# A change to a kernel

A Trainium2 kernel in Tile. Each change is traced through the code before it is run; then its result is given, and at the end why.

## The inputs

From the reference program:

~~~python
D_MODEL = 1024
BATCH = 1
SEQ = 512
DEPTH = 1
DEC_BATCH = 8
DEC_SEQ = 1
PAST_LEN = 4096
PAGE_SIZE = 128
N_RET_HEADS = 4
RET_DK = 256
RET_DV = 512
RET_QK = N_RET_HEADS * RET_DK
RET_V = N_RET_HEADS * RET_DV
CHUNK = 128
ROPE_BASE = 10000.0
CONV_CH = D_MODEL
CONV_WIDTH = 31
CONV_STATE = CONV_WIDTH - 1
D_FF = -(-(8 * D_MODEL) // (3 * 256)) * 256
EPS = 1e-6
SPLITS = [RET_QK, RET_QK, RET_V, RET_V, CONV_CH, CONV_CH, D_MODEL, D_MODEL]
D_IN = sum(SPLITS)
SPLIT_IDX = [int(v) for v in np.cumsum(SPLITS)[:-1]]
kernel_name = "retention_conformer_parallel_decoder_step"
_first_inputs = setup_inputs
_narrow_inputs = setup_inputs
~~~

The reference program's inputs, by name, type and shape:

~~~text
x_prompt: float32 [1, 512, 1024]
x_sample: float32 [8, 1, 1024]
c_prompt: float32 [1, 1024]
c_sample: float32 [8, 1024]
state_ret: float32 [1, 8, 4, 256, 512]
state_conv: float32 [1, 8, 30, 1024]
w_in: float32 [1, 1024, 10240]
w_ada: float32 [1, 1024, 6144]
b_ada: float32 [1, 6144]
g_pre1: float32 [1, 1024]
g_post1: float32 [1, 1024]
g_pre2: float32 [1, 1024]
g_post2: float32 [1, 1024]
conv_w: float32 [1, 31, 1024]
conv_b: float32 [1, 1024]
conv_ln_g: float32 [1, 1024]
conv_ln_b: float32 [1, 1024]
w_conv_out: float32 [1, 1024, 1024]
ret_gn_g: float32 [1, 2048]
w_ret_out: float32 [1, 2048, 1024]
w_out: float32 [1, 1024, 1024]
w_ffn_gate: float32 [1, 1024, 2816]
w_ffn_up: float32 [1, 1024, 2816]
w_ffn_down: float32 [1, 2816, 1024]
~~~

## The kernel

This version passes the check below. Parts that the changes do not touch are left out, as marked.

~~~python
from collections import deque
import numpy as np
import concourse.bass as bass
import concourse.tile as tile
from concourse import mybir
F32 = mybir.dt.float32
F32R = mybir.dt.float32r
I32 = mybir.dt.int32
AF = mybir.ActivationFunctionType
ALU = mybir.AluOpType
AX = mybir.AxisListType
PSUM = bass.MemoryType.PSUM
DRAM = bass.MemoryType.DRAM
P = 128
D = 1024
KT = 8
L = 512
NB = 8
T = L + NB
# ... lines 20 to 23 left out
CW = 31
# ... lines 25 to 28 left out
EPS = 1e-6
# ... lines 30 to 34 left out
V_PRE1, V_POST1, V_PRE2, V_POST2, V_CB, V_LNG, V_LNB = (8 * i for i in range(7))
# ... lines 36 to 39 left out
V_COLS = 384
# ... lines 41 to 48 left out
class Item:
    after = None
    def __init__(self, pe, post=None, pieces=(), cost=0.0, pre=None):
        self.pe, self.post, self.pieces, self.cost, self.pre = pe, post, list(pieces), cost, pre
class Piece:
    def __init__(self, k, src, shape, split=True):
        self.k, self.src, self.shape, self.want_split = k, src, list(shape), split
        self.raw = self.hi = self.lo = None
    def load(self):
        self.raw = self.k.t4(self.shape)
        self.k.nc.sync.dma_start(self.raw, self.src)
    def split(self):
        if self.want_split:
            self.hi, self.lo = self.k.split(self.raw, self.shape, late=self.k.late_w)
            self.raw = None
class Ctx:
    def __init__(self, tc, pools):
        self.tc, self.nc = tc, tc.nc
        self.big, self.mid, self.small, self.acc, self.ps, self.dram = pools
# ... lines 68 to 70 left out
        self.hq, self.lq = deque(), deque()
        self.late, self.late_w = [], []
# ... lines 73 to 75 left out
    def t4(self, shape, dt=F32):
        return self._t(self.big, shape, dt, "T4")
    def t2(self, shape, dt=F32):
        return self._t(self.mid, shape, dt, "T2")
# ... lines 80 to 83 left out
    def pps(self):
        return self._t(self.ps, [P, 512], F32, "ps")
# ... lines 86 to 95 left out
    def add(self, out, a, b):
        self.tt(out, a, b, ALU.add)
    def sub(self, out, a, b):
        self.tt(out, a, b, ALU.subtract)
    def mul(self, out, a, b):
        self.tt(out, a, b, ALU.mult)
# ... lines 102 to 104 left out
    def ts(self, out, a, s1, s2, op0, op1=None):
        self.dve(out, rate=1.92, extra=60)
        if op1 is None:
            self.nc.vector.tensor_scalar(out, a, s1, None, op0=op0)
        else:
            self.nc.vector.tensor_scalar(out, a, s1, s2, op0=op0, op1=op1)
    def act(self, out, a, func, bias=None, scale=None):
        kw = {}
        if bias is not None:
            kw["bias"] = bias
        if scale is not None:
            kw["scale"] = scale
        self.nc.scalar.activation(out, a, func, **kw)
    def copy(self, out, a):
        self.nc.scalar.copy(out, a)
    def split(self, raw, shape, tiles=None, late=None):
        if tiles is None:
            tiles = (self.t4(shape, F32R), self.t4(shape, F32R))
        hi, lo = tiles
        self.copy(hi, raw)
        if late is None:
            late = self.late
        late.append(lambda: self.sub(lo, raw, hi.bitcast(F32)))
        return hi, lo
    def settle(self, q):
        while q:
            q.pop(0)()
    def rsqrt(self, m, alloc):
        i1 = alloc(I32)
        self.ts(i1, m.bitcast(I32), 1, None, ALU.logical_shift_right)
        y = alloc(F32)
        self.ts(y.bitcast(I32), i1, -1.0, MAGIC, ALU.mult, ALU.add)
        a = alloc(F32)
        for _ in range(3):
            self.mul(a, y, y)
# ... lines 140 to 150 stand in the diff
            self.ts(y.bitcast(I32), i1, -1.0, MAGIC, ALU.mult, ALU.add)
            b["m"], b["y"], b["a"] = m, y, self.t2([P, n])
        def it(last):
            def f():
                m, y, a = b["m"], b["y"], b["a"]
                self.mul(a, y, y)
                self.stt(a, a, -0.5, m, ALU.mult, ALU.mult)
                self.stt(y, a, 1.5, y, ALU.add, ALU.mult)
                if last:
                    out["r"] = y
            return f
        self.task(q, 800, f0)
        for i in range(3):
            self.task(q, 1100, it(i == 2))
    def mm(self, out, w, x, start, stop):
        self.nc.tensor.matmul(out, lhsT=w, rhs=x, start=start, stop=stop)
    def task(self, q, cost, fn, tag=None):
        q.append((cost, fn, tag))
    def flush(self, q, tag):
        while any(t[2] == tag for t in q):
            q.popleft()[1]()
    def background(self):
        while True:
            q = self.hq if self.hq else self.lq
# ... lines 175 to 177 left out
            self.settle(self.late)
    def run(self, items, dma_ahead, split_ahead):
# ... lines 180 to 188 left out
        for i, it in enumerate(items):
# ... lines 190 to 192 left out
            while j < len(items) and t < split_ahead:
                if tops[j]:
                    want = max(want, min(tops[j], top + 3))
                t += items[j].cost
# ... lines 197 to 201 left out
            while done < min(len(pieces), want):
                pieces[done].split()
# ... lines 204 to 206 left out
            if it.pre:
                it.pre()
                self.settle(self.late)
            it.pe()
            self.pe_t += it.cost
# ... lines 212 to 218 left out
            if self.late and not self.late_w and self.lq:
                self.lq.popleft()[1]()
            self.settle(self.late_w)
            self.settle(self.late)
def layer_body(tc, ins, outs):
    nc = tc.nc
    with tc.tile_pool(name="big", bufs=T4_BUFS) as big, tc.tile_pool(name="mid", bufs=T2_BUFS) as mid, \
            tc.tile_pool(name="small", bufs=1) as small, \
            tc.tile_pool(name="acc", bufs=2, space=PSUM) as acc, \
            tc.tile_pool(name="ps", bufs=4, space=PSUM) as ps, \
            tc.tile_pool(name="dram", bufs=1, space=DRAM) as dram, tc.manual_schedule():
        emit(Ctx(tc, (big, mid, small, acc, ps, dram)), ins, outs)
def halves(ap2d):
    return ap2d.rearrange("p (a b) -> p a b", a=2)
def emit(k, ins, outs):
    nc = k.nc
    mul, add, sub = k.mul, k.add, k.sub
    vec = k.sm([P, V_COLS], "vec")
    cst = k.sm([P, C_COLS], "cst")
    cT = k.sm([P, KT, 9], "cT")
    nc.scalar.dma_start(cT, ins["cT"])
    nc.gpsimd.dma_start(vec, ins["vec"])
# ... lines 241 to 245 left out
    X = []
    for p in range(4):
        x = k.t4([P, 2, T])
        nc.sync.dma_start(x, ins["xT"][:, 2 * p:2 * p + 2, :])
        X.append(x)
    cs32 = k.sm([P, KT, 9], "cs32")
    k.act(cs32, cT, AF.Silu)
    cs = k.sm([P, KT, 18], "cs", F32R)
    k.copy(cs[:, :, 0:9].bitcast(F32R), cs32)
    sub(cs[:, :, 9:18], cs32, cs[:, :, 0:9].bitcast(F32))
# ... lines 256 to 268 left out
        return Item(pe, post, cost=1800)
    def ada_item(blk, native=False):
        pcs = [Piece(k, ada_src(blk, i), [P, 2, 512], split=not native) for i in range(4)]
        box = {}
        def post():
            e = k.t2([P, 512])
            n = 9 if native else 18
            k.copy(e[:n, :], box["ps"][:n, :])
            box["e"] = e
        def step(i):
            def pe():
                if i == 0:
                    box["ps"] = k.pps()
                t = box["ps"]
                pc = pcs[i]
                for c in range(2):
                    kt = 2 * i + c
                    if native:
                        k.mm(t[:9, :], cs32[:, kt, :], pc.raw[:, c, :], kt == 0, kt == KT - 1)
                    else:
                        k.mm(t[:18, :], cs[:, kt, :], pc.hi[:, c, :], kt == 0, False)
                        k.mm(t[:18, :], cs[:, kt, :], pc.lo[:, c, :], False, kt == KT - 1)
            return Item(pe, post if i == 3 else None, [pcs[i]], 1720 if native else 870)
        return [step(i) for i in range(4)] + [ada_finish(blk, lambda: box["e"], 9 if native else 18)]
    def fold(t, n, out=None):
        o = out if out is not None else k.t2([P, n])
        add(o, t[:, 0, :], t[:, 1, :])
        return o
    def rms_scale(ps_ap, n):
        m = k.t2([P, n])
        k.ts(m, ps_ap, 1.0 / D, EPS, ALU.mult, ALU.add)
        return k.rsqrt(m, lambda dt: k.t2([P, n], dt))
    box = {}
    def x_stats():
        sq = []
        for p in range(4):
            s = k.t4([P, 2, T])
            k.act(s, X[p], AF.Square)
            sq.append(s)
            if p % 2:
                add(sq[p - 1], sq[p - 1], sq[p])
        add(sq[0], sq[0], sq[2])
        box["sum"] = fold(sq[0], T)
    def col_sum_pe(src, dst, scale_cost=0):
        def pe():
            t = k.pacc()
            box[dst] = t
            for a in range(2):
                k.mm(t[:, a, :HT], ones, box[src][:, a * HT:(a + 1) * HT], True, True)
        return pe
    def x_stats_post():
        t = box["xs"]
        m = k.t2([P, T])
        k.ts(halves(m), t[:, :, :HT], 1.0 / D, EPS, ALU.mult, ALU.add)
        box["r"] = k.rsqrt(m, lambda dt: k.t2([P, T], dt))
    AM = k.sm([P, KT, 9], "AM")
    def scale_of(dst, gcol, mcol):
        g = vec[:, gcol:gcol + 8].unsqueeze(2).to_broadcast([P, KT, 9])
        k.stt(dst, mod[:, mcol:mcol + 8, :], 1.0, g, ALU.add, ALU.mult)
    H = []
    def scale_x():
        scale_of(AM, V_PRE1, 8)
        r = box["r"]
        for p in range(4):
            xs = X[p][:, :, L:T]
            mul(xs, xs, AM[:, 2 * p:2 * p + 2, 1:9])
            for s in range(2):
                k.stt(X[p][:, s, 0:L], X[p][:, s, 0:L], AM[:, 2 * p + s, 0:1], r[:, 0:L], ALU.mult, ALU.mult)
            mul(xs, xs, r[:, L:T].unsqueeze(1).to_broadcast([P, 2, NB]))
    def shift_x(ps):
        def f():
            for p in ps:
                x = X[p]
                hi, lo = k.t4([P, 2, T], F32R), k.t4([P, 2, T], F32R)
                kt = 2 * p
                add(x[:, :, L:T], x[:, :, L:T], mod[:, kt:kt + 2, 1:9])
                for s in range(2):
                    k.act(hi[:, s, 0:L], x[:, s, 0:L], AF.Identity, bias=mod[:, kt + s, 0:1])
                k.copy(hi[:, :, L:T], x[:, :, L:T])
                for s in range(2):
                    k.stt(lo[:, s, 0:L], x[:, s, 0:L], mod[:, kt + s, 0:1], hi[:, s, 0:L].bitcast(F32), ALU.add,
                          ALU.subtract)
                sub(lo[:, :, L:T], x[:, :, L:T], hi[:, :, L:T].bitcast(F32))
                H.append((hi, lo))
        return f
    def xin(S, kt, a):
        hi, lo = S[kt // 2]
        c = slice(a * HT, (a + 1) * HT)
        return hi[:, kt % 2, c], lo[:, kt % 2, c]
    def gemm_pe(wsrc, n, S, holder, sides=(0, 1), lo=0, hi=None):
        def pe():
# ... lines 360 to 362 left out
            for kt in range(lo, n if hi is None else hi):
                wh, wl = wsrc(kt)
                for a in sides:
                    xh, xl = xin(S, kt, a)
                    k.mm(t[:, a, :HT], wh, xh, kt == 0, False)
                    k.mm(t[:, a, :HT], wh, xl, False, False)
                for a in sides:
                    xh, _ = xin(S, kt, a)
                    k.mm(t[:, a, :HT], wl, xh, False, kt == n - 1)
        return pe
    def gemm(src, S, post, n=KT, sides=(0, 1), piece=None):
        pc = piece or Piece(k, src, [P, n, P])
        holder = {}
        pe = gemm_pe(lambda kt: (pc.hi[:, kt, :], pc.lo[:, kt, :]), n, S, holder, sides)
        it = Item(pe, lambda: post(holder["t"]), [pc], n * 3 * 111 * len(sides))
        it.parts = lambda c: [Item(gemm_pe(lambda kt: (pc.hi[:, kt, :], pc.lo[:, kt, :]), n, S, holder, sides, a, b),
                                   it.post if b == n else None, [pc], (b - a) * 3 * 111 * len(sides))
                              for a, b in ((0, c), (c, n))]
        return it
    def win(col):
        return ins["w_in"][col]
# ... lines 384 to 390 stand in the diff
    ada[1][4].after = shift_x((2, 3))
    x_stats()
    scv = k.sm([P, KT, NB], "scv")
    glu = {}
    conv = {}
    def conv_state():
        h2 = [k.t4([P, 15, KT, NB]) for _ in range(2)]
        for i in range(2):
            nc.sync.dma_start(h2[i], ins["sconv"][:, 15 * i:15 * i + 15])
        w = vec[:, V_CW:V_CW + KT * CW].rearrange("p (k t) -> p t k", t=CW)
        red = k.sm([P, KT, NB], "cred")
        def go(i):
            def f():
                mul(h2[i], h2[i], w[:, 15 * i:15 * i + 15].unsqueeze(3).to_broadcast([P, 15, KT, NB]))
            return f
        def rd(i):
            def f():
                k.dve(h2[i])
                nc.vector.tensor_reduce(out=scv if i == 0 else red, in_=h2[i].rearrange("p t k b -> p k b t"),
                                        op=ALU.add, axis=AX.X)
                if i == 1:
                    add(scv, scv, red)
                    add(scv, scv, vec[:, V_CB:V_CB + 8].unsqueeze(2).to_broadcast([P, KT, NB]))
            return f
        for i in range(2):
            k.task(k.lq, 1100, go(i))
            k.task(k.lq, 1100, rd(i))
        nc.sync.dma_start(outs["conv_s"][:, 0:CS - 1], ins["sconv"][:, 1:CS])
    def conv_pair(p):
        def wcol(s, sh):
            c = V_CW + (2 * p + s) * CW + CS - sh
            return vec[:, c:c + 1]
        def first():
            conv[p] = k.t4([P, 2, T])
            c, g = conv[p], glu[p]
            for s in range(2):
                j = 2 * p + s
                k.ts(c[:, s, 0:L], g[:, s, 0:L], wcol(s, 0), vec[:, V_CB + j:V_CB + j + 1], ALU.mult, ALU.add)
                k.stt(c[:, s, L:T], g[:, s, L:T], wcol(s, 0), scv[:, j, :], ALU.mult, ALU.add)
        def tap(sh):
            def f():
                c, g = conv[p], glu[p]
                for s in range(2):
                    k.stt(c[:, s, sh:L], g[:, s, 0:L - sh], wcol(s, sh), c[:, s, sh:L], ALU.mult, ALU.add)
                if sh == CW - 1:
                    del glu[p]
# ... lines 437 to 443 stand in the diff
            g = k.t2([P, T])
            k.act(halves(g), pv(t), AF.Sigmoid)
            box["sig"] = g
        def post_u(t, j=j):
            if j == 5:
                nc.sync.dma_start(csn, ins["rope"])
            if j % 2 == 0:
                glu[j // 2] = k.t4([P, 2, T])
            g = glu[j // 2]
            mul(halves(g[:, j % 2, :]), pv(t), halves(box["sig"]))
            if j == 1:
                conv_state()
            if j % 2:
                conv_pair(j // 2)
                p = j // 2
                nc.gpsimd.dma_start(outs["conv_p"][:, 2 * p:2 * p + 2, :], g[:, :, L - CS:L])
                nc.gpsimd.dma_start(outs["conv_s"][:, CS - 1, 2 * p:2 * p + 2, :], g[:, :, L:T])
# ... lines 461 to 468 stand in the diff
    qk_rows = [k._t(k.dram, [NB, 2, DK], F32, f"rows{h}") for h in range(NH)]
    vsm = k.sm([P, NH, 4, NB], "vsm")
    retacc = {}
    hd = [dict() for _ in range(NH)]
    def head_kq(h):
        d = hd[h]
        res = []
        for nm, base in (("k", 8 + 2 * h), ("q", 2 * h)):
            def post0(t, nm=nm):
                raw = k.t4([P, 2, T])
                tb = k.t2([P, T])
                mul(halves(raw[:, 0, :]), pv(t), cos)
                mul(halves(tb), pv(t), sin)
                d[nm + "raw"], d[nm + "tb"] = raw, tb
            def post1(t, nm=nm):
                raw, tb = d[nm + "raw"], d[nm + "tb"]
                tcr = k.t2([P, T])
                mul(halves(tcr), pv(t), sin)
                mul(halves(raw[:, 1, :]), pv(t), cos)
                sub(raw[:, 0, :], raw[:, 0, :], tcr)
                add(raw[:, 1, :], raw[:, 1, :], tb)
                d[nm] = k.split(raw, [P, 2, T])
                if nm == "q":
                    pr = k.sm([P, 2, NB], "qkprod")
                    mul(pr, d["qraw"][:, :, L:T], d["kraw"][:, :, L:T])
# ... lines 494 to 499 left out
    def head_rows(h):
        d = hd[h]
        def pe():
            t, u = k.pps(), k.pps()
            d["rows_ps"], d["qk_ps"] = t, u
            for i, nm in enumerate(("qraw", "kraw")):
                for dt in range(2):
                    nc.tensor.transpose(t[:NB, i * DK + dt * P:i * DK + (dt + 1) * P], d[nm][:, dt, L:T], ident)
            k.mm(u[:, 0:NB], ones, d["qkp"], True, True)
        def post():
            r = k.t2([P, 512])
            k.copy(r[:NB, :], d["rows_ps"][:NB, :])
            nc.gpsimd.dma_start(qk_rows[h], r[:NB, :].rearrange("b (i d) -> b i d", i=2))
            q16 = k.sm([P, NB], "qk16")
            k.ts(q16, d["qk_ps"][:, 0:NB], 1.0 / 16.0, None, ALU.mult)
            d["qk16"] = q16
        return Item(pe, post, cost=900)
    def bcast_rows(h, i, g):
        t = k.t4([P, 4, DK])
        nc.gpsimd.dma_start(t, qk_rows[h][4 * g:4 * g + 4, i, :].unsqueeze(0).to_broadcast([P, 4, DK]))
        return t
    def sample_y0(h):
        d = hd[h]
        s0 = {}
        def load(b):
            if b % 4 == 0:
                d["qb", b // 4] = bcast_rows(h, 0, b // 4)
            s0[b] = k.t4([P, 4, DK])
            nc.gpsimd.dma_start(s0[b], ins["sret"][h, b])
        def go(b):
            def f():
                if b + 2 < NB:
                    load(b + 2)
                for vt in range(4):
                    junk = k.t2([P, DK])
                    k.dve_t += 345
                    nc.vector.tensor_tensor_reduce(out=junk, in0=s0[b][:, vt, :], in1=d["qb", b // 4][:, b % 4, :],
                                                   op0=ALU.mult, op1=ALU.add, scale=1.0, scalar=0.0,
                                                   accum_out=d["y0"][:, vt, b:b + 1])
                del s0[b]
            return f
        def total():
            t = k.sm([P, 4, NB], "sg_t")
            mul(t, vsm[:, h], d["qk16"].unsqueeze(1).to_broadcast([P, 4, NB]))
            y = k.sm([P, 4, NB], "sg_y")
            k.stt(y, d["y0"], GAMMA[h] / 16.0, t, ALU.mult, ALU.add)
            d["sy"] = y
# ... lines 547 to 550 left out
        def queue():
            for b in range(NB):
                k.task(k.hq, 1400, go(b))
            k.task(k.hq, 300, total, tag=f"y0_{h}")
        return Item(start), Item(queue)
    def vb(ap):
        return ap.rearrange("p v b -> p b v")
    def sample_gn1(h):
# ... lines 559 to 563 left out
        def post():
# ... lines 565 to 568 left out
            k.stt(d["sy"], red.unsqueeze(1).to_broadcast([P, 4, NB]), -1.0 / DV, d["sy"], ALU.mult, ALU.add)
            sq = k.sm([P, 4, NB], "sg_t")
            mul(sq, d["sy"], d["sy"])
            d["ssq"] = sq
        return Item(pe, post, cost=430, pre=lambda: k.flush(k.hq, f"y0_{h}"))
# ... lines 574 to 592 left out
        return Item(pe, post, cost=430)
# ... lines 594 to 624 left out
        return Item(pe, post, cost=900)
    def head_scores(h):
# ... lines 627 to 629 left out
        def pre():
# ... lines 631 to 657 left out
    def head_vt(h):
# ... lines 659 to 661 left out
        for jt in range(4):
# ... lines 663 to 668 left out
            def post(jt=jt):
# ... lines 670 to 672 left out
                k.split(d["v_ps"], None, (hi[:, jt % 2, :], lo[:, jt % 2, :]))
            res.append(Item(pe, post, cost=440))
        return res
    def head_g(h):
# ... lines 677 to 679 left out
        for vt in range(4):
            def post(t, vt=vt):
                if vt % 2 == 0:
                    d["g"][vt // 2] = k.t4([P, 2, T])
                k.act(halves(d["g"][vt // 2][:, vt % 2, :]), pv(t), AF.Silu)
            res.append(gemm(win(32 + 4 * h + vt), H, post))
        return res
    def head_y(h):
# ... lines 688 to 692 left out
        for it in range(4):
# ... lines 694 to 704 left out
            def post(it=it):
# ... lines 706 to 712 left out
                k.ts(m, mv[:, :, 1], EPS, None, ALU.add)
# ... lines 714 to 717 left out
                r = k.rsqrt(m, al)
                nb = k.sm([P, 4], "gn_b")
                k.stt(nb, mv[:, :, 0], -1.0, r, ALU.mult, ALU.mult)
                for i in range(4):
                    if i % 2 == 0:
                        d["y"][i // 2] = k.t4([P, 2, DV])
                    k.act(d["y"][i // 2][:, i % 2, :], d["y_ps"][i], AF.Identity, bias=nb[:, i:i + 1],
                          scale=r[:, i:i + 1])
            res.append(Item(pe, post, cost=3 * (it + 1) * 216))
        return res
    def head_state(h):
# ... lines 729 to 741 left out
        def post():
            s = k.t4([P, 2, DV])
            k.copy(s, d["st_ps"])
            nc.gpsimd.dma_start(outs["ret_p"][h].rearrange("t p v -> p t v"), s)
        return Item(pe, post, cost=5200)
    def head_yt(h):
# ... lines 748 to 750 left out
        for vt in range(4):
# ... lines 752 to 757 left out
            def post(vt=vt):
                g = d["g"][vt // 2]
                s = vt % 2
                gn = vec[:, V_GN + 4 * h + vt:V_GN + 4 * h + vt + 1]
                k.stt(g[:, s, 0:L], d["yt_ps"], gn, g[:, s, 0:L], ALU.mult, ALU.mult)
                mul(g[:, s, L:T], g[:, s, L:T], d["sy"][:, vt, :])
                if s == 1:
                    d["gated"].append(k.split(g, [P, 2, T]))
            res.append(Item(pe, post, cost=440))
        return res
    def head_out(h):
        d = hd[h]
        res = []
        for i in range(4):
            pc = Piece(k, ins["w_ret_out"][h, i], [P, 2, 4, P])
            for s in range(2):
                m = 2 * i + s
                holder = {}
                def pe(pc=pc, s=s, holder=holder):
                    gemm_pe(lambda kt: (pc.hi[:, s, kt, :], pc.lo[:, s, kt, :]), 4, d["gated"], holder)()
                def post(m=m, holder=holder):
                    if h == 0:
                        if m % 2 == 0:
                            retacc[m // 2] = k.t4([P, 2, T])
                        k.copy(halves(retacc[m // 2][:, m % 2, :]), pv(holder["t"]))
                    else:
                        r = halves(retacc[m // 2][:, m % 2, :])
# ... lines 785 to 849 stand in the diff
        for grp in zip(*seqs):
            for g in grp:
                out += g if isinstance(g, list) else [g]
        return out
    for h in range(NH):
        kq, vs, gs = head_kq(h), head_v(h), head_g(h)
        y0a, y0b = sample_y0(h)
        if h == 0:
            items += kq + vs[:1] + [head_rows(h), y0a] + vs[1:3] + [y0b] + vs[3:]
        else:
# ... lines 860 to 870 stand in the diff
    def state_unit(h, b):
        box2 = {}
        def go():
            s0, kb = box2["s0"], box["kb", h, b // 4]
            kv = k.t4([P, 4, DK])
            for vt in range(4):
                k.act(kv[:, vt, :], kb[:, b % 4, :], AF.Copy, scale=vsm[:, h, vt, b:b + 1])
            def fin():
                k.stt(s0, s0, GAMMA[h], kv, ALU.mult, ALU.add)
                nc.gpsimd.dma_start(outs["ret_s"][h, b], s0)
            k.late.append(fin)
        def load():
            if b % 4 == 0:
                box["kb", h, b // 4] = bcast_rows(h, 1, b // 4)
            box2["s0"] = k.t4([P, 4, DK])
            nc.gpsimd.dma_start(box2["s0"], ins["sret"][h, b])
        return load, go
    us = [state_unit(h, b) for h in range(NH) for b in range(NB)]
    ns = [0]
    def with_states(seq, limit, step=1):
        out = []
        start = ns[0]
        def state_item(i):
# ... lines 894 to 901 left out
            return Item(pe)
# ... lines 903 to 909 left out
    def gr_item(j):
        def post(t):
            if j % 2 == 0:
                sgr[j // 2] = k.t4([P, 2, T])
            k.act(halves(sgr[j // 2][:, j % 2, :]), pv(t), AF.Sigmoid)
        return gemm(win(64 + j), H, post)
    gr = [gr_item(j) for j in range(KT)]
    yt, ro = head_yt(3), head_out(3)
    seq = [gr[0], sample_gn1(3), gr[1], gr[2], sample_gn2(3), gr[3], yt[0], yt[1], gr[4], yt[2], yt[3], ln_mean(), gr[5]]
    seq += ro[:4] + [ln_var()] + ro[4:] + gr[6:]
# ... lines 920 to 922 left out
    for j in range(KT):
        def post_c(t, j=j):
            if j % 2 == 0:
                sgc[j // 2] = k.t4([P, 2, T])
            k.act(halves(sgc[j // 2][:, j % 2, :]), pv(t), AF.Sigmoid)
        def post_o(t, j=j):
            p, s = j // 2, j % 2
            mc = k.t2([P, T])
            mul(halves(mc), pv(t), halves(sgc[p][:, s, :]))
            r = retacc[p][:, s, :]
            mul(r, r, sgr[p][:, s, :])
            add(r, r, mc)
            if s == 1:
                MG.append(k.split(retacc[p], [P, 2, T]))
                del retacc[p], sgr[p], sgc[p]
        gcs.append(gemm(win(72 + j), H, post_c))
        it = gemm(ins["w_conv_out"][j], CO, post_o)
        if j == 0:
            it.pre = lambda: k.flush(k.lq, "co")
# ... lines 942 to 966 left out
    GT = k.sm([P, KT, 9], "GT")
    AM2 = k.sm([P, KT, 9], "AM2")
    def side(ap, a):
        return ap[..., a * HT:(a + 1) * HT]
    def sq_pair(key, src, a, p, s=None, later=None):
        if s in (None, 0):
            run2[key, a, p] = k.t2([P, 2, HT])
        q = run2[key, a, p]
        k.act(q if s is None else q[:, s, :], src, AF.Square)
        if s in (None, 1) and 0 < p < 3:
            def f():
                add(run2[key, a, 0], run2[key, a, 0], run2.pop((key, a, p)))
            (later or k.late.append)(f)
    def proj_post(store, key, m, sides, gain):
        def post(t):
# ... lines 982 to 984 left out
            for a in sides:
# ... lines 986 to 990 left out
                sq_pair(key, q, a, m // 2, m % 2,
                        later=lambda f: k.task(k.hq, 700, f, tag=f"{key}_{a}_{m}"))
# ... lines 993 to 1001 left out
    def sum_pe(key, a):
        def pe():
            t = k.pps()
            box["sp"] = t
            for i, p in enumerate((0, 3)):
                q = run2.pop((key, a, p))
                for s in range(2):
                    k.mm(t[:, :HT], ones, q[:, s, :], i + s == 0, i + s == 2)
        return pe
    H2 = []
    def post1(a):
        def post():
            b = {}
            def muls(p):
                def f():
                    if a == 1:
                        sample_gain(MX, GT, p)
                    t = side(MX[p], a)
                    mul(t, t, b["r"].unsqueeze(1).to_broadcast([P, 2, HT]))
                return f
            def adds(p, later):
                def f():
                    x = side(XR[p], a)
                    add(x, x, side(MX[p], a))
                    sq_pair("x1", x, a, p, later=later.append)
                return f
            k.rsqrt_tasks(k.hq, box["sp"][:, :HT], HT, b)
            later = []
# ... lines 1030 to 1036 left out
    def pre2(a):
        def post():
# ... lines 1039 to 1041 left out
                def f():
                    u = side(MX[p], a)
                    mul(u, side(XR[p], a), b["r"].unsqueeze(1).to_broadcast([P, 2, HT]))
                return f
            def parts(p):
                def f():
                    u = side(MX[p], a)
                    if a == 0:
                        H2.append((k.t4([P, 2, T], F32R), k.t4([P, 2, T], F32R)))
                    hi, lo = (side(q, a) for q in H2[p])
                    for s in range(2):
                        kt = 2 * p + s
                        k.act(hi[:, s, :n], u[:, s, :n], AF.Identity, bias=mod[:, 24 + kt, 0:1],
                              scale=AM2[:, kt, 0:1])
                    w = k.t2([P, 2, HT])
                    if a == 1:
                        mul(w[:, :, n:], u[:, :, n:], AM2[:, 2 * p:2 * p + 2, 1:9])
                    for s in range(2):
                        kt = 2 * p + s
                        k.ts(w[:, s, :n], u[:, s, :n], AM2[:, kt, 0:1], mod[:, 24 + kt, 0:1], ALU.mult, ALU.add)
                    if a == 1:
                        add(w[:, :, n:], w[:, :, n:], mod[:, 24 + 2 * p:26 + 2 * p, 1:9])
                        k.copy(hi[:, :, n:], w[:, :, n:])
                    b[p] = lambda: sub(lo, w, hi.bitcast(F32))
                return f
            k.rsqrt_tasks(k.hq, box["sp"][:, :HT], HT, b)
            k.task(k.hq, 700, muls(0))
            for p in range(4):
                if p < 3:
                    k.task(k.hq, 700, muls(p + 1))
                k.task(k.hq, 700, parts(p))
                if p:
                    k.task(k.hq, 700, lambda p=p: b[p - 1]())
            k.task(k.hq, 700, lambda: b[3](), tag=f"pre2_{a}")
        return post
    def gains():
        mul(GT, mod[:, 16:24, :], vec[:, V_POST1:V_POST1 + 8].unsqueeze(2).to_broadcast([P, KT, 9]))
        scale_of(AM2, V_PRE2, 32)
    load_it = Item(load_x, gains)
    wpc = [Piece(k, ins["w_out"][j], [P, KT, P]) for j in range(KT)]
    def wout(j, sides):
        return gemm(None, MG, proj_post(MX, "mix", j, sides, GT), sides=sides, piece=wpc[j])
    def hflush(tag):
        return lambda: k.flush(k.hq, tag)
    items.append(load_it)
    for j in range(KT):
        items.append(wout(j, (0,)))
    wb = [wout(j, (1,)) for j in range(KT)]
    items += wb[:1]
    items.append(Item(sum_pe("mix", 0), post1(0), cost=1740, pre=hflush("mix_0_5")))
    items += wb[1:6]
    items.append(Item(sum_pe("x1", 0), pre2(0), cost=1740, pre=hflush("post1_0")))
    items += wb[6:] + ada2[10][:1]
    items.append(Item(sum_pe("mix", 1), post1(1), cost=1740, pre=hflush("mix_1_5")))
# ... lines 1096 to 1098 left out
    def ffn(f, sides, pcs):
        def post_g(t):
            g = k.t2([P, T])
            if len(sides) == 2:
                k.act(halves(g), pv(t), AF.Silu)
            else:
                k.act(side(g, sides[0]), t[:, sides[0], :HT], AF.Silu)
            box["sg"] = g
        def post_u(t):
            p, s = f // 2, f % 2
            if p not in ACT:
                ACT[p] = (k.t4([P, 2, T], F32R), k.t4([P, 2, T], F32R))
            hi, lo = ACT[p]
            g = box["sg"]
            if len(sides) == 2:
                mul(halves(g), pv(t), halves(g))
                k.split(g, None, (hi[:, s, :], lo[:, s, :]))
            else:
                a = sides[0]
                mul(side(g, a), t[:, a, :HT], side(g, a))
                k.split(side(g, a), None, (side(hi[:, s, :], a), side(lo[:, s, :], a)))
        return [gemm(None, H2, post_g, sides=sides, piece=pcs[0]),
                gemm(None, H2, post_u, sides=sides, piece=pcs[1])]
    fpc = [(Piece(k, ins["w_gate"][f], [P, KT, P]), Piece(k, ins["w_up"][f], [P, KT, P])) for f in range(NF)]
    for f in range(NLAG):
        its = ffn(f, (0,), fpc[f])
        if f == 0:
            its[0].pre = hflush("pre2_0")
            its.insert(1, Item(sum_pe("x1", 1), pre2(1), cost=1740, pre=hflush("post1_1")))
# ... lines 1128 to 1130 left out
    for f in range(NLAG):
        its = ffn(f, (1,), fpc[f])
        if f == 0:
            its[0].pre = hflush("pre2_1")
# ... lines 1135 to 1137 left out
    def down(m, sides, pcs):
        holder = {}
        post = proj_post(Y, "y", m, sides, GT2)
        res = []
        for c, pc in enumerate(pcs):
            def pe(c=c, pc=pc):
                if c == 0:
                    holder["t"] = k.pacc()
                t = holder["t"]
                for i in range(pc.shape[1]):
                    kt = 8 * c + i
                    for a in sides:
                        xh, xl = xin(ACT, kt, a)
                        k.mm(t[:, a, :HT], pc.hi[:, i, :], xh, kt == 0, False)
                        k.mm(t[:, a, :HT], pc.hi[:, i, :], xl, False, False)
                    for a in sides:
                        k.mm(t[:, a, :HT], pc.lo[:, i, :], xin(ACT, kt, a)[0], False, kt == NF - 1)
            res.append(Item(pe, (lambda: post(holder["t"])) if c == len(pcs) - 1 else None, [pc],
                            pc.shape[1] * 3 * 111 * len(sides)))
        return res
# ... lines 1158 to 1160 left out
    GT2 = k.sm([P, KT, 9], "GT2")
    def gains2():
        mul(GT2, mod[:, 40:48, :], vec[:, V_POST2:V_POST2 + 8].unsqueeze(2).to_broadcast([P, KT, 9]))
    def final(a):
        def post():
            r = rms_scale(box["sp"][:, :HT], HT)
            if a == 1:
                for p in range(4):
                    sample_gain(Y, GT2, p)
            def last(p):
                t, x = side(Y[p], a), side(XR[p], a)
                add(x, x, t)
                nc.sync.dma_start(outs["yT"][:, 2 * p:2 * p + 2, a * HT:(a + 1) * HT], x)
            for p in range(4):
                t = side(Y[p], a)
                mul(t, t, r.unsqueeze(1).to_broadcast([P, 2, HT]))
                if p:
                    last(p - 1)
            last(3)
# ... lines 1180 to 1193 stand in the diff
_IN_ORDER = ["xT", "cT", "vec", "cst", "w_ada", "w_in", "rope", "decay", "sconv", "sret", "w_ret_out", "w_conv_out",
             "w_out", "w_gate", "w_up", "w_down"]
_OUT_SHAPES = {
    "yT": (P, KT, T),
    "ret_p": (NH, 2, P, DV),
    "ret_s": (NH, NB, P, 4, DK),
    "conv_p": (P, KT, CS),
    "conv_s": (P, CS, KT, NB),
}
def _layouts(i):
    f = np.float32
    a = {n: np.asarray(v) for n, v in i.items()}
    xcat = np.concatenate([a["x_prompt"].reshape(L, D), a["x_sample"].reshape(NB, D)], 0)
    ccat = np.concatenate([a["c_prompt"].reshape(1, D), a["c_sample"].reshape(NB, D)], 0)
    def fm(m):
        return m.reshape(-1, KT, P).transpose(2, 1, 0)
    def tiles(w):
        n, m = w.shape
# ... lines 1212 to 1217 left out
    cw = a["conv_w"][0].T.reshape(KT, P, CW).transpose(1, 0, 2).reshape(P, KT * CW)
    vec = np.concatenate([col(a[nm][0]) for nm in ("g_pre1", "g_post1", "g_pre2", "g_post2", "conv_b", "conv_ln_g",
# ... lines 1220 to 1232 left out
    out = {
        "xT": fm(xcat), "cT": fm(ccat), "vec": vec, "cst": cst,
# ... lines 1235 to 1237 left out
        "sconv": a["state_conv"][0].reshape(NB, CS, KT, P).transpose(3, 1, 2, 0),
# ... lines 1239 to 1247 left out
def _returns(r):
    y = r["yT"].transpose(2, 1, 0).reshape(T, D)
    return (
        np.ascontiguousarray(y[:L]).reshape(1, L, D),
        np.ascontiguousarray(y[L:]).reshape(NB, 1, D),
        r["ret_p"].reshape(1, 1, NH, DK, DV),
        np.ascontiguousarray(r["ret_s"].transpose(1, 0, 4, 3, 2)).reshape(1, NB, NH, DK, DV),
        np.ascontiguousarray(r["conv_p"].transpose(2, 1, 0)).reshape(1, 1, CS, D),
        np.ascontiguousarray(r["conv_s"].transpose(3, 1, 2, 0)).reshape(1, NB, CS, D),
# ... lines 1257 to 1270 left out
~~~

## The check

Each version is built for the chip and then run in the instruction-level simulator with its race detector on. The run must end, and the outputs must be finite and agree with the reference within bounds. A version can fail by a data race, a semaphore race, a deadlock, NaN or inf, wrong values, a read of memory that it has not written, or a refusal by the build. The simulator fills memory that was never written with NaN and refuses most reads of bytes that still belong to an earlier tile. Tile gives a tile its slot at its first write; tiles of one tag take their slots in the order in which the code first writes them, while other ready work may be reordered; a deadlock over slots is found when the kernel is built.

## Change 1, to the kernel above

~~~diff
--- before.py
+++ after.py
@@ -140,11 +140,11 @@
             self.stt(a, a, -0.5, m, ALU.mult, ALU.mult)
             self.stt(y, a, 1.5, y, ALU.add, ALU.mult)
         return y
-    def rsqrt_tasks(self, q, ps_ap, n, out):
+    def rsqrt_tasks(self, q, ps_ap, n, out, two=False):
         b = {}
         def f0():
             m = self.t2([P, n])
-            self.ts(m, ps_ap, 1.0 / D, EPS, ALU.mult, ALU.add)
+            self.ts(halves(m) if two else m, ps_ap, 1.0 / D, EPS, ALU.mult, ALU.add)
             i1 = self.t2([P, n], I32)
             self.ts(i1, m.bitcast(I32), 1, None, ALU.logical_shift_right)
             y = self.t2([P, n])
@@ -384,7 +384,7 @@
     def pv(t):
         return t[:, :, :HT]
     items = []
-    ada = {b: ada_item(b, native=True) for b in range(4)}
+    ada = {b: ada_item(b, native=b >= 2) for b in range(4)}
     ada2 = {b: ada_item(b, native=b >= 10) for b in range(4, 12)}
     ada[3][4].after = scale_x
     ada[0][4].after = shift_x((0, 1))
@@ -437,7 +437,17 @@
             return f
         k.task(k.lq, 1300, first)
         for sh in range(1, CW):
-            k.task(k.lq, 1300, tap(sh), tag="conv" if sh == CW - 1 else None)
+            k.task(k.lq, 1300, tap(sh))
+        def total():
+            if p == 0:
+                box["lt"] = k.t2([P, T])
+                add(box["lt"], conv[0][:, 0, :], conv[0][:, 1, :])
+                return
+            for s in range(2):
+                add(box["lt"], box["lt"], conv[p][:, s, :])
+            if p == 3:
+                box["lns"] = box["lt"]
+        k.task(k.lq, 1300, total, tag="conv" if p == 3 else None)
     csn = k.t4([P, 2, T])
     for j in range(KT):
         def post_a(t, j=j):
@@ -461,8 +471,9 @@
         ga, gu = gemm(win(56 + j), H, post_a), gemm(win(48 + j), H, post_u)
         if j == 0:
             a, u = ga.parts(4), gu.parts(4)
-            items += ada[2][:4] + [Item(col_sum_pe("sum", "xs"), x_stats_post, cost=870)] + ada[3][:2] + ada[2][4:]
-            items += ada[3][2:4] + ada[0][:1] + ada[3][4:] + ada[0][1:] + [a[0], u[0]] + ada[1] + [a[1], u[1]]
+            items += ada[2][:2] + [Item(col_sum_pe("sum", "xs"), x_stats_post, cost=870)] + ada[2][2:4] + ada[3][:2]
+            items += ada[2][4:] + ada[3][2:4] + ada[0][:2] + ada[3][4:] + ada[0][2:] + [a[0], u[0]] + ada[1]
+            items += [a[1], u[1]]
         else:
             items += [ga, gu]
     cos, sin = halves(csn[:, 0, :]), halves(csn[:, 1, :])
@@ -785,65 +796,52 @@
                         add(r, pv(holder["t"]), r)
                 res.append(Item(pe, post, [pc], 4 * 6 * 111))
         return res
-    def ln_sums(key):
-        def f0():
-            t = k.t4([P, 2, T])
-            box["lt"] = t
-            add(t, conv[0], conv[1])
-        def f1():
-            add(box["lt"], box["lt"], conv[2])
-        def f2():
-            add(box["lt"], box["lt"], conv[3])
-        def f3():
-            box[key] = fold(box["lt"], T)
-        for f in (f0, f1, f2):
-            k.task(k.lq, 1150, f)
-        k.task(k.lq, 620, f3, tag=key)
     def ln_mean():
         def post():
             m = k.t2([P, T])
             k.ts(halves(m), pv(box["lm"]), 1.0 / D, None, ALU.mult)
             sq = {}
-            for p in range(4):
-                def f(p=p):
-                    sub(conv[p], conv[p], m.unsqueeze(1).to_broadcast([P, 2, T]))
-                    s = k.t4([P, 2, T])
-                    k.act(s, conv[p], AF.Square)
-                    sq[p] = s
-                k.task(k.lq, 1150, f)
-                def g(p=p):
-                    if p:
-                        add(sq[0], sq[0], sq[p])
-                        del sq[p]
-                if p:
-                    k.task(k.lq, 1150, g)
+            def f(p):
+                sub(conv[p], conv[p], m.unsqueeze(1).to_broadcast([P, 2, T]))
+                sq[p] = k.t4([P, 2, T])
+                k.act(sq[p], conv[p], AF.Square)
+            def g(p):
+                add(sq[0], sq[0], sq.pop(p))
             def fin():
                 box["lnv"] = fold(sq[0], T)
+            for fn, p in ((f, 0), (f, 1), (f, 2), (g, 1), (f, 3), (g, 2), (g, 3)):
+                k.task(k.lq, 1150, lambda fn=fn, p=p: fn(p))
             k.task(k.lq, 620, fin, tag="lnv")
-        return Item(col_sum_pe("lns", "lm"), post, cost=870, pre=lambda: k.flush(k.lq, "lns"))
+        return Item(col_sum_pe("lns", "lm"), post, cost=870, pre=lambda: k.flush(k.lq, "conv"))
     CO = []
     def ln_var():
         def post():
-            t = box["lv"]
             b = {}
-            def f0():
-                m = k.t2([P, T])
-                k.ts(halves(m), pv(t), 1.0 / D, EPS, ALU.mult, ALU.add)
-                b["r"] = k.rsqrt(m, lambda dt: k.t2([P, T], dt))
-            f0()
-            for p in range(4):
-                def f(p=p):
-                    c = conv[p]
-                    mul(c, c, b["r"].unsqueeze(1).to_broadcast([P, 2, T]))
+            k.rsqrt_tasks(k.lq, pv(box["lv"]), T, b, two=True)
+            def f(ps):
+                for p in ps:
+                    mul(conv[p], conv[p], b["r"].unsqueeze(1).to_broadcast([P, 2, T]))
+                for p in ps:
                     for s in range(2):
                         kt = 2 * p + s
-                        k.act(c[:, s, :], c[:, s, :], AF.Silu, bias=vec[:, V_LNB + kt:V_LNB + kt + 1],
+                        c = conv[p][:, s, :]
+                        k.act(c, c, AF.Silu, bias=vec[:, V_LNB + kt:V_LNB + kt + 1],
                               scale=vec[:, V_LNG + kt:V_LNG + kt + 1])
-                def g(p=p):
-                    CO.append(k.split(conv[p], [P, 2, T]))
-                    del conv[p]
-                k.task(k.lq, 1150, f)
-                k.task(k.lq, 1150, g, tag="co" if p == 3 else None)
+            later = []
+            def g(p):
+                CO.append(k.split(conv.pop(p), [P, 2, T], late=later))
+            def last(p):
+                later.pop(0)()
+            k.task(k.lq, 2300, lambda: f((0, 1)))
+            k.task(k.lq, 0, lambda: g(0))
+            k.task(k.lq, 0, lambda: g(1))
+            k.task(k.lq, 1150, lambda: last(0))
+            k.task(k.lq, 1150, lambda: last(1))
+            k.task(k.lq, 2300, lambda: f((2, 3)))
+            k.task(k.lq, 0, lambda: g(2))
+            k.task(k.lq, 0, lambda: g(3))
+            k.task(k.lq, 1150, lambda: last(2))
+            k.task(k.lq, 1150, lambda: last(3), tag="co")
         return Item(col_sum_pe("lnv", "lv"), post, cost=870, pre=lambda: k.flush(k.lq, "lnv"))
     def interleave(*seqs):
         out = []
@@ -860,11 +858,9 @@
             yt, ro = head_yt(h - 1), head_out(h - 1)
             items += [kq[0], sample_gn1(h - 1), kq[1], kq[2], sample_gn2(h - 1), kq[3], yt[0], yt[1], vs[0], yt[2],
                       yt[3]]
-            items += [head_rows(h), y0a, vs[1]] + ro[:2] + [vs[2]] + ro[2:4] + [y0b, vs[3]]
+            items += [vs[1], head_rows(h), y0a] + ro[:2] + [vs[2]] + ro[2:4] + [vs[3], y0b]
             items += ro[4:]
         sc, vt = head_scores(h), head_vt(h)
-        if h == 2:
-            items.append(Item(lambda: ln_sums("lns")))
         items += [head_kt(h), sc[0], sc[1], gs[0], sc[2], sc[3], gs[1], vt[0], vt[1], gs[2], vt[2], vt[3], gs[3]]
         items += head_y(h)
         items.append(head_state(h))
@@ -1180,14 +1176,14 @@
         return post
     dp = [down_pieces(m) for m in range(KT)]
     items.append(Item(gains2))
-    for m in range(KT - 2):
+    for m in range(KT - 3):
         items += down(m, (0, 1), dp[m])
-    items += down(6, (0,), dp[6])
-    items += down(7, (0,), dp[7])
-    items += down(6, (1,), dp[6])
-    items.append(Item(sum_pe("y", 0), final(0), cost=1740, pre=hflush("y_0_5")))
-    items += down(7, (1,), dp[7])
-    items.append(Item(sum_pe("y", 1), final(1), cost=1740, pre=hflush("y_1_5")))
+    for m in range(KT - 3, KT):
+        items += down(m, (0,), dp[m])
+    da = Item(sum_pe("y", 0), final(0), cost=1740, pre=hflush("y_0_5"))
+    db = Item(sum_pe("y", 1), final(1), cost=1740, pre=hflush("y_1_5"))
+    b5, b6, b7 = (down(m, (1,), dp[m]) for m in range(KT - 3, KT))
+    items += b5[:1] + [da] + b5[1:] + b6 + b7 + [db]
     k.run(items, DMA_AHEAD, SPLIT_AHEAD)
     while k.lq:
         k.lq.popleft()[1]()
~~~

### Trace

**Step 1. Hunks in order.**
- `rsqrt_tasks`: new flag `two`; f0 writes `halves(m)` (tag T2).
- `ada`: blocks 0 and 1 are now split: 18 rows of a "ps" bank, `hi`/`lo` pieces in T4.
- `conv_pair`: new `total` task with a long-lived T2 tile `box["lt"]`; the tag "conv" is only on pair 3.
- First items: new order of the ada steps and `col_sum_pe`.
- `ln_sums` goes; `ln_mean` has a new task order; `ln_var` defers its rsqrt and its splits.
- Heads 1 to 3: `vs[1]` goes before `head_rows`, `vs[3]` before `y0b`; the h == 2 item goes.
- Tail: `down` of m = 5, 6, 7 is now done one side at a time, where before only 6 and 7 were.

**Step 2. `two`.** T = 520 and HT = T/2 = 260. `pv(box["lv"])` is [P, 2, 260] and `halves(m)` is [P, 2, 260]. VectorE may read PSUM, with one PSUM input here. Callers without `two` keep [P, 260]. The shapes agree.

**Step 3. ada split.** Is `cs` ready and complete? `k.copy(cs[:, :, 0:9]...)` and `sub(cs[:, :, 9:18], ...)` run before `k.run`. `step` takes `pc.hi` and `pc.lo` with start only at kt == 0, stop at kt == 7 on `lo`; `e[:18]` is copied and `ada_finish` gets 18. Blocks 4 to 9 take this same printed path.

**Step 4. First items.** Order: ada2[0:2], column sum, ada2[2:4], ada3[0:2], ada2[4], ada3[2:4], ada0[0:2], ada3[4] (then `scale_x`), ada0[2:5] (then `shift_x((0, 1))`), a[0], u[0], ada1 (then `shift_x((2, 3))`), a[1], u[1]. `scale_x` needs `box["r"]`, set by the column sum's post, and blocks 2 and 3, both finished. a[0] reads kt 0..3, that is H[0] and H[1], both appended. a[1] reads kt 4..7 after H[2] and H[3]. At most one open ada bank plus a finish bank fit in the four "ps" slots. The two acc tiles of a and u stay open over ada1, which uses "ps" only. Order holds.

**Step 5. `total`.** The lq is FIFO, so pair 0 makes `lt` = conv[0] halves summed; pairs 1, 2, 3 add two halves each, eight rows of D in all. `scv` tasks are queued at j == 1 before pair 0. `box["lns"]` is set at p == 3, and `k.flush(k.lq, "conv")` drains up to it before the column sum. `p` is the argument of `conv_pair` and nothing rebinds it. The values are right.

**Step 6. `ln_mean`.** Runs f0, f1, f2, g1, f3, g2, g3. Each g(p) follows f(p); `sq.pop(p)` is taken once; the peak is three squares. `lambda fn=fn, p=p` binds early. `fin` is last, with tag "lnv".

**Step 7. `ln_var`.** `b["r"]` is set by the third iteration task, before f((0, 1)) in FIFO order. `later` receives the subs for 0 and 1, popped in that order, then 2 and 3. An empty list is not None, so `split` uses it. The tag "co" sits on the final sub, and the first conv-out gemm flushes it. Question: can the acc tile of `lv` be held too long? The old code read it in the post at once; now f0 waits in lq while ro[4] and ro[5] each presumably take one of two acc slots. If f0 came after the DVE post of ro[5], ro[4] and ro[5] would have to share the other acc slot. Lines 175 to 177 and 212 to 218, which decide when lq runs, are left out. The line `if self.late and not self.late_w and self.lq` pops one task whenever a late sub is pending, which may pull f0 early. This place stays open.

**Step 8. Heads.** `head_rows` still follows kq; `bcast_rows` reads `qk_rows` in y0a, which follows `head_rows`. `total` in `sample_y0` reads `vsm[:, h]`; it is flushed at the next head's `sample_gn1`, after all vs. Moving `vs[3]` earlier is harmless to the values.

**Step 9. Tail order.** 5(0), 6(0), 7(0), b5[0], da, b5[1:], b6, b7, db. `da` pops run2 for side 0, p = 0 and 3, written by 0(0), 1(0), 6(0), 7(0); `hflush("y_0_5")` covers the adds for p = 1 and 2. b5[0] opens an acc tile while da uses "ps". Values and tags are fine.

**Step 10. Tail slots.** What is alive in T4-sized tiles at the last chunk of 7(0)?
- ACT: f runs 0..21 (D_FF 2816 / 128 = 22), 11 pairs of (hi, lo): 22 tiles, all needed by b5, b6, b7.
- XR: 4, read by `final`. Y: 4, as Y[3] is written from 6(0). Their allocation lines are left out, but `side` slices them in halves of HT, so each is [P, 2, T], 4160 bytes.
- Weights: `kt = 8 * c + i` up to 21 gives 3 pieces per m, each with hi and lo from `t4`. The pieces of 5, 6 and 7 are all read again by side 1 through the same `dp[m]`: 3 × 3 × 2 = 18.

Total 22 + 4 + 4 + 18 = 48. Before the change only 6 and 7 were held: 12, so 42.

**Step 11. Can the tag have 48 slots?** `T4_BUFS` is left out, so bytes bound it. A slot is 2 × 520 × 4 = 4160 bytes, and 48 × 4160 = 199,680. The Trainium skill's SBUF page gives about 208 KiB usable per partition, leaving about 13,100. Small tiles: vec 1536, ident and ones in cst 1024, cT 288, cs32 288, cs 576, mod (48 × 9) 1728, four gains 1152, scv and cred 512, vsm 512: 7616. That leaves about 5,500, two T2 slots of 2080. Yet `rsqrt` over [P, T] alone holds m, y and a, three slots (6240 bytes), and at `da` run2 of side 0 (p = 0, 3) and side 1 (p = 0) are also alive: six slots, 12,480 bytes. 199,680 + 7616 + 12,480 = 219,776, which is about 6,900 over. So T4 has fewer than 48 slots, while the old 42 gives 174,720 and fits.

**Step 12. Consequence.** Some hi or lo of piece set 7 finds no free slot. The earliest release is that of set 5, after the b5 matmuls. Those stand behind 7(0) in the PE order under `manual_schedule`, and 7(0) waits for the missing split. ACT, XR and Y are released later still. This is a cycle over slots, found at build. It assumes that hidden `run` lines do not load a piece twice; side 1 reads the same `pc.hi`, which supports that.

**Step 13. Weighing.** The tail shortage follows from byte counts on any schedule; the `lv` tile in step 7 is only possible, and would be the same class. No value fault or race appears. The forecast is a slot deadlock, reported while the kernel is built.

Verdict before the run: it deadlocks (chance of passing: 12 in 100).

### Result

The version deadlocked.

~~~text
DeadlockException: Deadlock detected!
Tile T4_1669_13061 (needed by I-13063, InstTensorCopy from kernel.py::119) is waiting for a slot of tag 'T4' of pool 'big' (bufs=44); all of that tag's slots are held by T4_1199_8608, T4_1200_8610, T4_1201_8612, T4_1202_8614, T4_1313_9372, T4_1314_9373, T4_1338_9556, T4_1339_9557, T4_1376_9984, T4_1377_9985, T4_1405_10254, T4_1406_10255, T4_1434_10524, T4_1435_10525, T4_1463_10794, T4_1464_10795, T4_1492_11064, T4_1493_11065, T4_1521_11334, T4_1522_11335, T4_1545_11589, T4_1546_11590, T4_1565_11821, T4_1566_11822, T4_1585_12053, T4_1586_12054, T4_1606_12325, T4_1629_12640, T4_1648_12866, T4_16 [cut]
If the tiles on a line above must be live at the same time, raise bufs= for their tag or give some of them another tag.
  line 1263, in kernel: with _tile.TileContext(nc) as tc:
~~~

## Trying a fix

Steps 10 to 12 found this. The tag has `bufs=44`; step 10 counted 48. T4_1669 is written by `self.copy` (line 119), likely a `hi` of set 7. Only two sets may await side 1, so m = 5 must run both sides together.

~~~diff
--- before.py
+++ after.py
@@ -1177,12 +1177,12 @@
     dp = [down_pieces(m) for m in range(KT)]
     items.append(Item(gains2))
-    for m in range(KT - 3):
+    for m in range(KT - 2):
         items += down(m, (0, 1), dp[m])
-    for m in range(KT - 3, KT):
+    for m in range(KT - 2, KT):
         items += down(m, (0,), dp[m])
     da = Item(sum_pe("y", 0), final(0), cost=1740, pre=hflush("y_0_5"))
     db = Item(sum_pe("y", 1), final(1), cost=1740, pre=hflush("y_1_5"))
-    b5, b6, b7 = (down(m, (1,), dp[m]) for m in range(KT - 3, KT))
-    items += b5[:1] + [da] + b5[1:] + b6 + b7 + [db]
+    b6, b7 = (down(m, (1,), dp[m]) for m in range(KT - 2, KT))
+    items += b6[:1] + [da] + b6[1:] + b7 + [db]
     k.run(items, DMA_AHEAD, SPLIT_AHEAD)
     while k.lq:
~~~

Holding sets 6 and 7 gives 22 + 4 + 4 + 12 = 42 tiles, which leaves two of the 44 slots for raw pieces. The early `da` stays behind the first chunk of side 1; it takes a "ps" bank and T2 tiles, no T4 slot, and side 0 is complete by then. The stall came in the tail, so the `lv` tile of step 7 likely got through. A value fault or race hidden by the failed build remains the main risk. Chance of passing: 86 in 100.

The patched version passed the check.

The run confirms that the slot shortage is gone; the patched version was not run on a chip. The patch cures the fault for the check and keeps the early `da`. It gives up the one-sided order of m = 5, so no matmul of m = 5 stands behind `da`. "must run both sides together" is too strong: separate pieces loaded for side 1 would also release set 5. The try's counts rest on left-out allocation lines.

## Why change 1 failed

When no slot of its tag is free, a tile waits until one is released. It can never start if every such release stands behind its own readers. The message shows every slot held; that the holders still have readers is read from the code. Before the change, m = 5 ran both sides before 6 began, so only two weight sets were carried over to side 1.

On a chip. The build stops while the instructions are being ordered, so no program exists and nothing reaches a chip.

The trace in hindsight. The forecast was right. Steps 10 and 12 decided it. Step 11 has one false count, "six slots, 12,480 bytes": side 0's run2 tiles are read by the matmuls whose sum `rsqrt` waits for, so they need not be alive beside its three tiles. Side 1 still holds p = 0 and, since m = 4 ran both sides, p = 2: five slots, 10,400 bytes. The total is 217,696, over by about 4,900, so the conclusion stands. Step 10 leaves out `raw` tiles, so the stop likely comes earlier in set 7. Step 11 guessed `cst`; step 12 rested on hidden `run` lines. Step 7's "whenever a late sub is pending" is too wide: the line that it quotes also needs `late_w` empty and a task in `lq`. Its doubt over `lv` is settled for the check: that code stands in the patched version, which passed.

To carry over. When a change splits a GEMM into two passes that reuse the same loaded pieces, count every tile held between the passes, raw copies included, against the tag's slots. Then check whether the release stands behind the instruction that needs the next slot.
